# A change to a kernel

A Trainium2 kernel in Tile for eight cores. Each change is traced through the code before it is run; then its result is given, and at the end why.

## The inputs

From the reference program:

~~~python
D_MODEL = 1024
BATCH = 1
SEQ = 1024
DEPTH = 2
N_META = 16
BLOCK = 128
META_PAD = BLOCK - N_META
RMS_EPS = 1e-6
NEG_INF = -1e30
LRU_WIDTH = D_MODEL // 2
LRU_HEADS = 8
LRU_BLOCK_W = LRU_WIDTH // LRU_HEADS
CONV_W = 4
LRU_C = 8.0
ATT_HEADS = 8
ATT_KV_HEADS = 2
ATT_HEAD_DIM = 64
WINDOW = 128
ROPE_THETA = 500000.0
ROT_DIM = ATT_HEAD_DIM // 4
Q_WIDTH = ATT_HEADS * ATT_HEAD_DIM
KV_WIDTH = ATT_KV_HEADS * ATT_HEAD_DIM
AB_IN_WIDTH = 2 * LRU_WIDTH + Q_WIDTH + 2 * KV_WIDTH
AB_OUT_WIDTH = LRU_WIDTH + Q_WIDTH
SPLIT_AB = (LRU_WIDTH, 2 * LRU_WIDTH, 2 * LRU_WIDTH + Q_WIDTH, 2 * LRU_WIDTH + Q_WIDTH + KV_WIDTH)
RET_HEADS = 4
RET_QK_DIM = D_MODEL // RET_HEADS
RET_V_DIM = 2 * D_MODEL // RET_HEADS
RET_THETA = 10000.0
RET_IN_WIDTH = 6 * D_MODEL
SPLIT_RET = (D_MODEL, 2 * D_MODEL, 4 * D_MODEL)
D_FF = -(-8 * D_MODEL // (3 * 256)) * 256
kernel_name = 'hybrid_rglru_swa_retention_block'
F32 = jnp.float32
~~~

The reference program's inputs, by name, type and shape, before any split over the cores:

~~~text
x: bfloat16 [1, 1024, 1024]
meta_tokens: bfloat16 [16, 1024]
mix_norm_ab: bfloat16 [1, 1024]
ab_w_in: bfloat16 [1, 1024, 1792]
lru_conv_w: bfloat16 [1, 4, 512]
lru_conv_b: bfloat16 [1, 512]
lru_w_a: bfloat16 [1, 8, 64, 64]
lru_b_a: bfloat16 [1, 8, 64]
lru_w_i: bfloat16 [1, 8, 64, 64]
lru_b_i: bfloat16 [1, 8, 64]
lru_lambda: bfloat16 [1, 512]
q_norm: bfloat16 [1, 64]
k_norm: bfloat16 [1, 64]
attn_sinks: bfloat16 [1, 8]
ab_w_out: bfloat16 [1, 1024, 1024]
mix_norm_ret: bfloat16 [1, 1024]
ret_w_in: bfloat16 [1, 1024, 6144]
ret_w_out: bfloat16 [1, 2048, 1024]
ffn_norm: bfloat16 [2, 1024]
ffn_w_gu: bfloat16 [2, 1024, 5632]
ffn_w_down: bfloat16 [2, 2816, 1024]
~~~

## The kernel

This version passes the check below. Parts that the changes do not touch are left out, as marked.

~~~python
from contextlib import ExitStack
import numpy as np
import ml_dtypes
import concourse.bass as bass
import concourse.tile as tile
from concourse import mybir
from concourse.kernels.custom_comms.mesh import (
    tile_mesh_allgather_device,
    tile_mesh_alltoall_device,
)
BF = mybir.dt.bfloat16
F32 = mybir.dt.float32
ACT = mybir.ActivationFunctionType
ALU = mybir.AluOpType
AX = mybir.AxisListType
GROUPS = [list(range(8))]
EPS = 1e-6
T = 1040
OWN = 130
NPBF = ml_dtypes.bfloat16
def input_shard_spec():
    return {}
def _tables():
# ... lines 24 to 27 left out
    for b in range(9):
        rows = np.arange(16) if b == 0 else np.arange(128)
        p = rows if b == 0 else 16 + 128 * (b - 1) + rows
        c, s = np.cos(ang[p]), np.sin(ang[p])
        att[rows, b, 0] = np.concatenate([c, c], -1)
        att[rows, b, 1] = np.concatenate([-s, s], -1)
    f_ret = 10000.0 ** (-np.arange(128) / 128.0)
    ang = f_ret[:, None] * np.concatenate([pos[16:], pos[:16]])[None, :]
    tp = np.concatenate([pos[16:], pos[:16]]) - 520.0
    c, s = np.cos(ang), np.sin(ang)
    ret = np.zeros((4, 128, 2, 2, T), np.float64)
    for h in range(4):
        lg = np.log1p(-(2.0 ** (-5.0 - h)))
        dq = np.exp(lg * tp)
        dk = np.exp(-lg * tp) / 16.0
        ret[h, :, 0, 0], ret[h, :, 0, 1] = c * dq, s * dq
        ret[h, :, 1, 0], ret[h, :, 1, 1] = c * dk, s * dk
    j = np.arange(128)
    cst = np.zeros((128, 512), np.float32)
    cst[:, 0:128] = np.eye(128)
    cst[:, 128:256] = np.where(j[None, :] > j[:, None], 0.0, -1e30)
    cst[:, 256:384] = np.where(j[None, :] <= j[:, None], 0.0, -1e30)
    cst[:, 384:512] = j[:, None] <= j[None, :]
    return att, ret.astype(NPBF), cst.astype(NPBF)
def kernel(tc, ins, outs):
    nc = tc.nc
    att_np, ret_np, cst_np = _tables()
    att_d = nc.inline_tensor(att_np, name="att_tab")
    ret_d = nc.inline_tensor(ret_np, name="ret_tab")
    cst_d = nc.inline_tensor(cst_np, name="cst_tab")
    pid = nc.sync.partition_id()
    pg = nc.gpsimd.partition_id()
    pa = nc.scalar.partition_id()
    es = ExitStack()
    with es:
        _body(tc, nc, ins, outs, att_d, ret_d, cst_d, pid, pg, pa, es)
def _body(tc, nc, ins, outs, att_d, ret_d, cst_d, pid, pg, pa, es):
    es.enter_context(nc.allow_non_contiguous_dma(reason="small parameter loads"))
    cp = es.enter_context(tc.sbuf_pool(name="const", bufs=1))
    wp = es.enter_context(tc.sbuf_pool(name="wring", bufs=1))
    ap = es.enter_context(tc.sbuf_pool(name="act", bufs=1))
    ph0 = ExitStack()
    p0 = ph0.enter_context(tc.sbuf_pool(name="ph0", bufs=1, side="right"))
    pp0 = ph0.enter_context(tc.psum_pool(name="psph0", bufs=1))
    x = ins["x"]
    mt = ins["meta_tokens"]
    wi = ins["ab_w_in"]
    cst = cp.tile([128, 512], BF, name="cst")
    nc.sync.dma_start(cst[:], cst_d[:, :])
    ident, mask, caus = cst[:, 0:128], cst[:, 128:384], cst[:, 384:512]
    wab = p0.tile([128, 8, 320], BF, name="wab")
    kv = pa // 4
    def pload(name, src):
        t = cp.tile([128, 8], BF, name=name + "_b")
        nc.scalar.dma_start(t[:], src.rearrange("(k p) -> p k", p=128))
        return t
    def pconv(name, t):
        f = cp.tile([128, 8], F32, name=name)
        nc.vector.tensor_copy(f[:], t[:])
        return f
    g_ab_b = pload("g_ab", ins["mix_norm_ab"][0, :])
    xm = p0.tile([19, 1024], BF, name="xm")
    nc.sync.dma_start(xm[0:16], mt[:, :])
    nc.sync.dma_start(xm[16:19], x[0, 509:512, :])
    ORDER = (1, 5, 2, 6, 3, 7, 4, 8)
    x_sb = {}
    for b in ORDER:
        x_sb[b] = p0.tile([128, 1024], BF, name="x_sb", tag="x_sb", bufs=4)
    def load_x(b):
        nc.sync.dma_start(x_sb[b][:], x[0, (b - 1) * 128:b * 128, :])
    for (o, off) in ((128, pa * 64 + 1024), (192, kv * 64 + 1536), (256, kv * 64 + 1664),
# ... lines 99 to 103 left out
    qkg_b = cp.tile([128, 128], BF, name="qkg_b")
    nc.sync.dma_start(qkg_b[:, 0:64], ins["q_norm"][0, :].partition_broadcast(128))
    nc.sync.dma_start(qkg_b[:, 64:128], ins["k_norm"][0, :].partition_broadcast(128))
    att_t = p0.tile([128, 9, 2, 16], F32, name="att_t")
    nc.sync.dma_start(att_t[:], att_d[:, :, :, :])
    vec_b = cp.tile([128, 9], BF, name="vec_b")
    wbd = cp.tile([128, 2, 128], BF, name="wbd")
# ... lines 111 to 121 left out
    for b in ORDER[2:]:
        load_x(b)
    g_f0_b = pload("g_f0", ins["ffn_norm"][0, :])
    g_rt_b = pload("g_rt", ins["mix_norm_ret"][0, :])
    g_f1_b = pload("g_f1", ins["ffn_norm"][1, :])
    xo = p0.tile([128, 1024], BF, name="xo")
    nc.sync.dma_start(xo[:], x[0, bass.ds(pid * 128, 128), :])
    xom = p0.tile([2, 1024], BF, name="xom")
    nc.sync.dma_start(xom[:], mt[bass.ds(pid * 2, 2), :])
    def wchunk():
        return wp.tile([128, 4096], BF, name="wchunk", tag="w8", bufs=13)
    ab_out = []
    wo = ins["ab_w_out"]
    for c in range(2):
        t = wchunk()
        v = t[:].rearrange("p (r n) -> p r n", r=4)
        nc.sync.dma_start(v[0:64], wo[0, c * 256:(c + 1) * 256, :].rearrange("(r p) n -> p r n", p=64))
        nc.sync.dma_start(v[64:128], wo[0, 512 + c * 256:512 + (c + 1) * 256, :].rearrange("(r p) n -> p r n", p=64))
        ab_out.append(v)
    def load_ffn(l):
        gu, dn = [], []
        src = ins["ffn_w_gu"][l].rearrange("(k p) n -> p k n", p=128)
        for c in range(11):
            t = wchunk()
            v = t[:].rearrange("p (k n) -> p k n", k=8)
            nc.sync.dma_start(v[:, :, 0:256], src[:, :, c * 256:(c + 1) * 256])
            nc.sync.dma_start(v[:, :, 256:512], src[:, :, 2816 + c * 256:2816 + (c + 1) * 256])
            gu.append(v)
        src = ins["ffn_w_down"][l].rearrange("(k p) n -> p k n", p=128)
        for c in range(6):
            t = wchunk()
            n = 4 if c < 5 else 2
            v = t[:].rearrange("p (k n) -> p k n", k=4)
            for i in range(0, n, 2):
                nc.sync.dma_start(v[:, i:i + 2], src[:, c * 4 + i:c * 4 + i + 2, :])
            dn.append(v)
        return gu, dn
    gu0, dn0 = load_ffn(0)
    rw = ins["ret_w_in"][0].rearrange("(k p) n -> p k n", p=128)
    hd = pid // 2
    rot = cp.tile([128, 2, 2, T], BF, name="rot")
    nc.sync.dma_start(rot[:], ret_d[bass.ds(hd, 1), :, :, :, :].rearrange("o p a b t -> p (o a) b t"))
    wqk = wchunk()[:].rearrange("p (k n) -> p k n", k=8)
    nc.sync.dma_start(wqk[:, :, 0:256], rw[:, :, bass.ds(hd * 256, 256)])
    nc.sync.dma_start(wqk[:, :, 256:512], rw[:, :, bass.ds(hd * 256 + 1024, 256)])
    wv = wchunk()[:].rearrange("p (k n) -> p k n", k=8)
    nc.sync.dma_start(wv[:, :, 0:256], rw[:, :, bass.ds(pid * 256 + 2048, 256)])
    wg = []
    for c in range(4):
        v = wchunk()[:].rearrange("p (k n) -> p k n", k=8)
        for i in range(2):
            nc.sync.dma_start(v[:, 4 * i:4 * i + 4], rw[:, 4 * i:4 * i + 4, 4096 + c * 512:4096 + (c + 1) * 512])
        wg.append(v)
    wro = []
    rsrc = ins["ret_w_out"][0].rearrange("(k p) n -> p k n", p=128)
    for c in range(4):
        v = wchunk()[:].rearrange("p (k n) -> p k n", k=4)
        for i in range(0, 4, 2):
            nc.sync.dma_start(v[:, i:i + 2], rsrc[:, c * 4 + i:c * 4 + i + 2, :])
        wro.append(v)
    gu1, dn1 = load_ffn(1)
    g_ab = pconv("g_ab", g_ab_b)
    W = p0.tile([128, 8, 448], BF, name="W")
    for k in range(8):
        nc.vector.tensor_scalar(W[:, k, 128:320], wab[:, k, 128:320], g_ab[:, k:k + 1], None, ALU.mult)
    for k in range(8):
        nc.vector.scalar_tensor_tensor(W[:, k, 320:448], wab[:, k, 128:256], g_ab[:, k:k + 1], W[:, k, 128:256], ALU.mult, ALU.subtract)
    for k in range(8):
        nc.gpsimd.tensor_scalar(W[:, k, 0:128], wab[:, k, 0:128], g_ab[:, k:k + 1], None, ALU.mult)
    qkg = cp.tile([128, 128], F32, name="qkg")
    nc.vector.tensor_copy(qkg[:], qkg_b[:])
    idf = cp.tile([128, 128], F32, name="idf")
    nc.vector.tensor_copy(idf[:], ident)
    ones = cp.tile([128, 128], BF, name="ones")
    nc.vector.memset(ones[:], 1.0)
    mhalf = cp.tile([128, 8], F32, name="mhalf")
    nc.vector.memset(mhalf[:], -0.5)
    eps_t = cp.tile([128, 1], F32, name="eps_t")
    nc.vector.memset(eps_t[:], EPS)
    vec = cp.tile([128, 9], F32, name="vec")
    hb = cp.tile([128, 2], F32, name="hb")
    nsink = cp.tile([128, 1], F32, name="nsink")
    sp = cp.tile([128, 8], F32, name="sp")
    ch = cp.tile([128, 2], F32, name="ch")
    dg = cp.tile([128, 4, 128], BF, name="dg")
    def params():
        nc.vector.tensor_copy(vec[:], vec_b[:])
        nc.vector.tensor_scalar(hb[:], vec[:, 1:3], 0.5, None, ALU.mult)
# ... lines 210 to 226 left out
    NL = 528
    y = ap.tile([128, 8, OWN], BF, name="y")
    hT = ap.tile([128, 8, OWN], F32, name="hT")
    xr = p0.tile([128, 3 + NL], BF, name="xr")
    nc.gpsimd.memset(xr[:, 0:19], 0.0)
    gb = p0.tile([128, NL], F32, name="gb", tag="gbhs")
    v_sb = p0.tile([128, 9, 64], BF, name="v_sb")
    qT = p0.tile([64, T], F32, name="qT")
    kT = p0.tile([64, T], F32, name="kT")
    xT = p0.tile([128, 9, 8, 128], BF, name="xT")
    xc = p0.tile([128, NL], BF, name="xc")
    th_a = p0.tile([128, NL], F32, name="th_a")
    th_i = p0.tile([128, NL], BF, name="th_i")
    a_t = p0.tile([128, NL], F32, name="a_t")
    m_t = p0.tile([128, NL], F32, name="m_t")
    gel = p0.tile([128, NL], BF, name="gel")
    def pst(shape, dt=F32, tag="pt", bufs=2):
        return pp0.tile(shape, dt, name="psb", tag=tag, bufs=bufs)
    def project(blocks, P):
        nb = len(blocks)
        b0 = blocks[0][0]
        qk = p0.tile([128, 2, 2, 64], F32, name="qk", tag="qk", bufs=2)
        st = p0.tile([128, 2, 2], F32, name="st", tag="st%d" % b0)
        for bi, (b, src) in enumerate(blocks):
            junk = p0.tile([128, 1024], BF, name="junk", tag="junk", bufs=1)
# ... lines 252 to 265 left out
        Q = P if b0 else 16
        n2 = nb * 2
        qf = qk[0:Q, 0:nb].rearrange("p b a d -> p (b a) d")
        sq = p0.tile([128, 4, 64], F32, name="sq", tag="sq", bufs=2)
        qr = p0.tile([128, 4], F32, name="qr", tag="qr", bufs=2)
# ... lines 271 to 276 left out
        r2 = p0.tile([128, 2, 2, 16], F32, name="r2", tag="r2", bufs=2)
        qv = qk[0:Q, 0:nb]
        bstep = 1 if nb == 1 else blocks[1][0] - b0
        def tab(i, lo, hi):
            t = att_t[0:Q, b0:b0 + (nb - 1) * bstep + 1:bstep, i, lo:hi]
            return t.unsqueeze(2).to_broadcast([Q, nb, 2, hi - lo])
# ... lines 283 to 299 left out
        for bi, (b, src) in enumerate(blocks):
# ... lines 301 to 303 left out
        rb = p0.tile([128, 2, 128], F32, name="rb", tag="rb", bufs=2)
# ... lines 305 to 315 left out
    def scores(blocks):
        nb = len(blocks)
        meta = blocks[0] == 0
        P = 16 if meta else 128
        asm = p0.tile([128, 5, 2], F32, name="asm", tag="asm", bufs=3)
        p_t = p0.tile([128, 2, 272], BF, name="p_t", tag="p_t", bufs=2)
        S, Ws = [], []
        for i, b in enumerate(blocks):
# ... lines 324 to 326 left out
            if meta:
                W_ = 16
                nc.tensor.matmul(sps[0:16, 0:16], ident[0:16, 0:16], mask[0:16, 128:144], start=True, stop=False, skip_group_check=True)
                nc.tensor.matmul(sps[0:16, 0:16], qT[:, 0:16], kT[:, 0:16], start=False, stop=True, skip_group_check=True)
            else:
                m0 = 128 if b == 1 else 0
                k0 = q0 if b == 1 else q0 - 128
                W_ = 16 + 256 - m0
# ... lines 335 to 342 left out
        A = asm[0:P, :, 0:nb]
# ... lines 344 to 349 left out
    def values(state):
        blocks, Ws, p_t = state
        nb = len(blocks)
        meta = blocks[0] == 0
        P = 16 if meta else 128
        pT = p0.tile([128, 2, 2, 128], BF, name="pT", tag="pT", bufs=2)
        pTm = p0.tile([16, 2, 128], BF, name="pTm", tag="pTm", bufs=2)
# ... lines 357 to 380 left out
    def lru(c0, c1):
        n = c1 - c0
        pt = pst([128, 512])
# ... lines 384 to 396 left out
        w0 = p0.tile([128, 272], F32, name="w0", tag="w0", bufs=1)
        for (p_, d0) in (((0, 64), c0), ((64, 128), max(c0, 16))):
# ... lines 399 to 405 left out
            nc.gpsimd.tensor_tensor(gel[sl, d0:c1], u_, g_, ALU.mult)
    def xblk(b):
        return (b, x_sb[b][:])
    project([(0, xm[:, :])], 19)
    params()
    project([xblk(1), xblk(5)], 128)
    s0 = scores([0])
# ... lines 413 to 428 left out
    hs = p0.tile([128, NL], F32, name="hs", tag="gbhs")
# ... lines 430 to 432 left out
    h0e = p0.tile([128, 1], F32, name="h0e")
# ... lines 434 to 446 left out
    for k in range(8):
        nc.tensor.transpose(tp[:, k, 0:2], xom[:, k * 128:(k + 1) * 128], ident[0:2, 0:2])
    nc.vector.tensor_copy(hT[:, :, 128:130], tp[:, :, 0:2])
    yall = ap.tile([128, 8, OWN], BF, name="yall")
    tile_mesh_alltoall_device(tc, yall[:], y[:], replica_groups=GROUPS)
    ph0.close()
    p1 = es.enter_context(tc.sbuf_pool(name="ph1", bufs=1, side="right", reuse_waits="tile"))
    pp = es.enter_context(tc.psum_pool(name="psph1", bufs=1))
    def ps(shape, dt=F32, tag="ps", bufs=7):
        return pp.tile(shape, dt, name="psb", tag=tag, bufs=bufs)
    g_f0, g_rt, g_f1 = pconv("g_f0", g_f0_b), pconv("g_rt", g_rt_b), pconv("g_f1", g_f1_b)
    sqt = p1.tile([128, 8, OWN], BF, name="sqt")
    def residual(d, pt, n, scale, gain, hg):
        if scale is not None:
            tmp = p1.tile([128, OWN], F32, name="rtmp", tag="rtmp", bufs=2)
            nc.vector.tensor_tensor(tmp[:, 0:n], pt, scale[:, 0:n], ALU.mult)
            nc.vector.tensor_tensor(hT[:, d, 0:n], hT[:, d, 0:n], tmp[:, 0:n], ALU.add)
        else:
            nc.vector.tensor_tensor(hT[:, d, 0:n], hT[:, d, 0:n], pt, ALU.add)
        nc.scalar.mul(hg[:, d, 0:n], hT[:, d, 0:n], gain[:, d:d + 1])
        nc.scalar.activation(sqt[:, d, 0:n], hT[:, d, 0:n], ACT.Square)
    def rstd(n, name):
        pt = ps([128, 512])
        for k in range(8):
            nc.tensor.matmul(pt[:, 0:n], ones[:], sqt[:, k, 0:n], start=(k == 0), stop=(k == 7))
        rs = p1.tile([128, OWN], F32, name=name)
        nc.scalar.activation(rs[:, 0:n], pt[:, 0:n], ACT.Sqrt, scale=1.0 / 1024, bias=eps_t[:])
        nc.vector.reciprocal(rs[:, 0:n], rs[:, 0:n])
        return rs
    def hidden(hg, rsf, gu, n):
        hid = p1.tile([128, 22, OWN], BF, name="hid", tag="hid", bufs=1)
        rs = None
        for c in range(11):
            pgt, put = ps([128, 2, 256]), ps([128, 2, 256])
            for (dst, o) in ((pgt, 0), (put, 256)):
                for i in range(2):
                    for k in range(8):
                        nc.tensor.matmul(dst[:, i, 0:n], gu[c][:, k, o + i * 128:o + (i + 1) * 128], hg[:, k, 0:n], start=(k == 0), stop=(k == 7))
            if rs is None:
                rs = rsf()
            gs = p1.tile([128, 2, OWN], F32, name="gs", tag="gsr", bufs=2)
            nc.vector.tensor_tensor(gs[:, :, 0:n], pgt[:, :, 0:n], rs[:, 0:n].unsqueeze(1).to_broadcast([128, 2, n]), ALU.mult)
            sg = p1.tile([128, 2, OWN], BF, name="sg", tag="sg", bufs=2)
            nc.scalar.activation(sg[:, :, 0:n], gs[:, :, 0:n], ACT.Silu)
            nc.vector.tensor_tensor(hid[:, 2 * c:2 * c + 2, 0:n], sg[:, :, 0:n], put[:, :, 0:n], ALU.mult)
        return hid, rs
    hg0 = p1.tile([128, 8, OWN], BF, name="hg0", tag="hg0")
    for d in range(8):
        pt = ps([128, 512])
        for r in range(8):
            nc.tensor.matmul(pt[:, 0:OWN], ab_out[r // 4][:, r % 4, d * 128:(d + 1) * 128], yall[:, r, :], start=(r == 0), stop=(r == 7))
        residual(d, pt[:, 0:OWN], OWN, None, g_f0, hg0)
    hid, rs0 = hidden(hg0, lambda: rstd(OWN, "rs0"), gu0, OWN)
    hgr = p1.tile([128, 8, OWN], BF, name="hgr")
    hall = [p1.tile([128, 8, 2, OWN], BF, name="hall%d" % i, tag="big%d" % i) for i in range(4)]
    for d in range(8):
        pt = ps([128, 512])
        for k in range(22):
            nc.tensor.matmul(pt[:, 0:OWN], dn0[k // 4][:, k % 4, d * 128:(d + 1) * 128], hid[:, k, :], start=(k == 0), stop=(k == 21))
        residual(d, pt[:, 0:OWN], OWN, rs0, g_rt, hgr)
        if d % 2 == 1:
            tile_mesh_allgather_device(tc, hall[d // 2][:].rearrange("p r k t -> p r (k t)"),
                                       hgr[:, d - 1:d + 1, :].rearrange("p k t -> p (k t)"),
                                       "R p f -> S p R f", replica_groups=GROUPS)
    rsr = rstd(OWN, "rsr")
    rall = p1.tile([128, 8, OWN], F32, name="rall", tag="tA")
    tile_mesh_allgather_device(tc, rall[:], rsr[:], "R p f -> S p R f", replica_groups=GROUPS)
    hm = p1.tile([128, 8, 16], BF, name="hm")
    for i in range(4):
        nc.vector.tensor_copy(hm[:, 2 * i:2 * i + 2].rearrange("p k (r t) -> p r k t", t=2), hall[i][:, :, :, 128:130])
    sgT = p1.tile([128, 16, 128], BF, name="sgT")
    def gate(c):
        pt = ps([128, 4, 128])
        for i in range(4):
            for k in range(8):
                nc.tensor.matmul(pt[:, i, :], wg[c][:, k, i * 128:(i + 1) * 128], hgr[:, k, 0:128], start=(k == 0), stop=(k == 7))
        gs = p1.tile([128, 4, 128], F32, name="gsr", tag="gsr", bufs=2)
        nc.vector.tensor_tensor(gs[:], pt[:], rsr[:, 0:128].unsqueeze(1).to_broadcast([128, 4, 128]), ALU.mult)
        nc.scalar.activation(sgT[:, c * 4:c * 4 + 4, :], gs[:], ACT.Silu)
    gate(0)
    gate(1)
    rx = rall[:, :, 0:128]
    rm = rall[:, :, 128:130]
    r2x = p1.tile([128, 8, OWN], F32, name="r2x", tag="tB")
    nc.vector.tensor_tensor(r2x[:], rall[:], rall[:], ALU.mult)
    for a in range(2):
        src = rall if a == 0 else r2x
        for i in range(2):
            nc.vector.tensor_tensor(rot[:, a, i, 0:1024].rearrange("p (r t) -> p r t", r=8), rot[:, a, i, 0:1024].rearrange("p (r t) -> p r t", r=8), src[:, :, 0:128], ALU.mult)
            nc.vector.tensor_tensor(rot[:, a, i, 1024:T].rearrange("p (r t) -> p r t", r=8), rot[:, a, i, 1024:T].rearrange("p (r t) -> p r t", r=8), src[:, :, 128:130], ALU.mult)
    qkr = p1.tile([128, 2, 2, T], BF, name="qkr")
    for (s0, ns, d0, n) in ((0, 8, 1024, 16), (0, 4, 0, 512), (4, 4, 512, 512)):
        for a in range(2):
            raw = p1.tile([128, 2, 512], BF, name="raw", tag="raw", bufs=2)
            for hh in range(2):
                pt = ps([128, 512])
                for k in range(8):
                    nc.tensor.matmul(pt[:, 0:n], wqk[:, k, a * 256 + hh * 128:a * 256 + (hh + 1) * 128],
                                     hm[:, k, :] if n == 16 else hall[k // 2][:, s0:s0 + ns, k % 2, 0:128], start=(k == 0), stop=(k == 7))
                nc.scalar.copy(raw[:, hh, 0:n], pt[:, 0:n])
            u = p1.tile([128, 2, 512], BF, name="u", tag="u", bufs=2)
            cs, sn = rot[:, a, 0, d0:d0 + n], rot[:, a, 1, d0:d0 + n]
            q1, q2 = raw[:, 0, 0:n], raw[:, 1, 0:n]
            nc.vector.tensor_tensor(u[:, 0, 0:n], q2, sn, ALU.mult)
            nc.vector.tensor_tensor(u[:, 1, 0:n], q1, sn, ALU.mult)
            nc.vector.tensor_tensor(q1, q1, cs, ALU.mult)
            nc.vector.tensor_tensor(q2, q2, cs, ALU.mult)
            nc.vector.tensor_tensor(qkr[:, a, 0, d0:d0 + n], q1, u[:, 0, 0:n], ALU.subtract)
            nc.vector.tensor_tensor(qkr[:, a, 1, d0:d0 + n], q2, u[:, 1, 0:n], ALU.add)
    vr = p1.tile([128, 9, 256], BF, name="vr", tag="tC")
    kt = p1.tile([128, 9, 2, 128], BF, name="kt", tag="tD")
    for c in range(9):
        P = 16 if c == 0 else 128
        d0 = 1024 if c == 0 else (c - 1) * 128
        pt = ps([128, 512])
        for k in range(8):
            lh = hm[:, k, :] if c == 0 else hall[k // 2][:, c - 1, k % 2, 0:128]
            nc.tensor.matmul(pt[0:P, 0:256], lh, wv[:, k, 0:256], start=(k == 0), stop=(k == 7))
        nc.scalar.copy(vr[0:P, c, :], pt[0:P, 0:256])
        tk = ps([128, 2, 128], BF)
        for hh in range(2):
            nc.tensor.transpose(tk[0:P, hh, :], qkr[:, 1, hh, d0:d0 + P], ident)
        nc.scalar.copy(kt[0:P, c], tk[0:P])
    ot = p1.tile([128, 8, 2, 128], BF, name="ot", tag="tB")
    stp = pp.tile([128, 2, 256], F32, name="stp", tag="st", bufs=1)
    for c in range(9):
        P = 16 if c == 0 else 128
        d0 = 1024 if c == 0 else (c - 1) * 128
        if c > 0:
            stb = p1.tile([128, 2, 256], BF, name="stb", tag="stb", bufs=2)
            nc.scalar.copy(stb[:], stp[:])
            sp_ = ps([128, 512])
            for hh in range(2):
                nc.tensor.matmul(sp_[:, 0:128], qkr[:, 1, hh, d0:d0 + 128], qkr[:, 0, hh, d0:d0 + 128], start=(hh == 0), stop=(hh == 1))
            sT = p1.tile([128, 128], BF, name="sT", tag="sT", bufs=2)
# ... lines 582 to 592 left out
    oall = p1.tile([128, 8, 2, 128], BF, name="oall", tag="tA")
# ... lines 594 to 596 left out
    so = p1.tile([128, 16, 128], BF, name="so", tag="tC")
    og = p1.tile([128, 16, 128], BF, name="og", tag="tD")
# ... lines 599 to 601 left out
    pt = ps([128, 4, 128])
# ... lines 603 to 605 left out
    rh = p1.tile([128, 4, 128], F32, name="rh")
    nc.scalar.activation(rh[:], pt[:], ACT.Sqrt, scale=1.0 / 512, bias=eps_t[:])
    nc.vector.reciprocal(rh[:], rh[:])
    rb = p1.tile([128, 4, 128], BF, name="rb")
    nc.vector.tensor_copy(rb[:], rh[:])
    for h in range(4):
        nc.vector.tensor_tensor(og[:, 4 * h:4 * h + 4, :], og[:, 4 * h:4 * h + 4, :], rb[:, h, :].unsqueeze(1).to_broadcast([128, 4, 128]), ALU.mult)
    hg1 = p1.tile([128, 8, OWN], BF, name="hg1", tag="hg0")
    for d in range(8):
        pt = ps([128, 512])
        for k in range(16):
            nc.tensor.matmul(pt[:, 0:128], wro[k // 4][:, k % 4, d * 128:(d + 1) * 128], og[:, k, :], start=(k == 0), stop=(k == 15))
        residual(d, pt[:, 0:128], 128, None, g_f1, hg1)
    hid, rs1 = hidden(hg1, lambda: rstd(128, "rs1"), gu1, 128)
    rtok = p1.tile([128, 1], F32, name="rtok")
    pt = ps([128, 512])
    for k in range(8):
        nc.tensor.matmul(pt[:, 0:1], sqt[:, k, 0:128], ones[:, 0:1], start=(k == 0), stop=(k == 7))
    nc.vector.tensor_scalar(rtok[:], pt[:, 0:1], 1.0 / 1024, EPS, ALU.mult, ALU.add)
    nc.gpsimd.tensor_tensor(rtok[:], rtok[:], mhalf[:, 0:1], ALU.pow)
    htok = p1.tile([128, 1024], F32, name="htok", tag="tB")
    for q in range(2):
        pt = ps([128, 512])
        for i in range(4):
            nc.tensor.transpose(pt[:, i * 128:(i + 1) * 128], hT[:, q * 4 + i, 0:128], idf[:])
        nc.scalar.copy(htok[:, q * 512:(q + 1) * 512], pt[:])
    res = p1.tile([128, 1024], BF, name="res")
    NQ = 4
    w = 1024 // NQ
    for q in range(NQ):
        pt = ps([128, 512])
        for k in range(22):
            nc.tensor.matmul(pt[:, 0:w], hid[:, k, 0:128], dn1[k // 4][:, k % 4, q * w:(q + 1) * w], start=(k == 0), stop=(k == 21))
        nc.vector.scalar_tensor_tensor(res[:, q * w:(q + 1) * w], pt[:, 0:w], rtok[:], htok[:, q * w:(q + 1) * w], ALU.mult, ALU.add)
        ro = p1.tile([128, 8, w], BF, name="ro%d" % q, tag="big%d" % q)
        tile_mesh_allgather_device(tc, ro[:], res[:, q * w:(q + 1) * w], "R p f -> S p R f", replica_groups=GROUPS)
        nc.sync.dma_start(outs[0][0, :, q * w:(q + 1) * w].rearrange("(r p) n -> p r n", p=128), ro[:])
~~~

## The check

Each version is built for the chip and then run in the instruction-level simulator with its race detector on. The run must end, and the outputs must be finite and agree with the reference within bounds. A version can fail by a data race, a semaphore race, a deadlock, NaN or inf, wrong values, a read of memory that it has not written, or a refusal by the build. The simulator fills memory that was never written with NaN and refuses most reads of bytes that still belong to an earlier tile. Tile gives a tile its slot at its first write; tiles of one tag take their slots in the order in which the code first writes them, while other ready work may be reordered; a deadlock over slots is found when the kernel is built.

## Change 1, to the kernel above

~~~diff
--- before.py
+++ after.py
@@ -7,6 +7,13 @@
 from concourse.kernels.custom_comms.mesh import (
     tile_mesh_allgather_device,
     tile_mesh_alltoall_device,
+)
+from concourse.kernels.custom_comms.operand import DstId, remote_transfer
+from concourse.libnrt import (
+    TRN2_NUM_CORES_PER_NODE as NODE,
+    PhysicalAddress,
+    get_dma_mask_from_physical,
+    logical_to_physical_core_id,
 )
 BF = mybir.dt.bfloat16
 F32 = mybir.dt.float32
@@ -35,13 +42,13 @@
     ang = f_ret[:, None] * np.concatenate([pos[16:], pos[:16]])[None, :]
     tp = np.concatenate([pos[16:], pos[:16]]) - 520.0
     c, s = np.cos(ang), np.sin(ang)
-    ret = np.zeros((4, 128, 2, 2, T), np.float64)
+    ret = np.zeros((8, 128, 2, T), np.float64)
     for h in range(4):
         lg = np.log1p(-(2.0 ** (-5.0 - h)))
         dq = np.exp(lg * tp)
         dk = np.exp(-lg * tp) / 16.0
-        ret[h, :, 0, 0], ret[h, :, 0, 1] = c * dq, s * dq
-        ret[h, :, 1, 0], ret[h, :, 1, 1] = c * dk, s * dk
+        ret[2 * h, :, 0], ret[2 * h, :, 1] = c * dq, s * dq
+        ret[2 * h + 1, :, 0], ret[2 * h + 1, :, 1] = c * dk, s * dk
     j = np.arange(128)
     cst = np.zeros((128, 512), np.float32)
     cst[:, 0:128] = np.eye(128)
@@ -61,6 +68,37 @@
     es = ExitStack()
     with es:
         _body(tc, nc, ins, outs, att_d, ret_d, cst_d, pid, pg, pa, es)
+def _peers(n_sends, logical, phys_of, ranks):
+    me = phys_of[logical]
+    out, taken, per = [], 0, 16 // n_sends
+    for r in ranks:
+        dst = phys_of[logical - logical % 8 + r]
+        free = get_dma_mask_from_physical(me, dst) & ~taken
+        mask = sum(1 << e for e in [e for e in range(16) if free >> e & 1][:per])
+        assert bin(mask).count("1") == per
+        taken |= mask
+        out.append((dst, mask))
+    return out
+def _pair_send(tc, out, in_, slots=None):
+    table = {}
+    for parity in (0, 1):
+        phys_of = [logical_to_physical_core_id(l, parity, trn_type="TRN2") for l in range(NODE)]
+        for l in range(NODE):
+            ranks = [(l % 8) ^ 1] + ([l % 8] if slots else [])
+            table[parity, phys_of[l]] = (l % 2, _peers(len(ranks), l, phys_of, ranks))
+    alike = all(table[0, p] == table[1, p] for p in range(NODE))
+    n_eng = 16
+    with tc.collective(replica_groups=GROUPS, shared_outs=[out], sems=1, alternate_barrier_sems=True) as cc:
+        for arm in tc.SwitchCoreId([mybir.EngineType.Pool], n=NODE if alike else 4 * NODE):
+            par, sends = table[arm.node_id_4 & 1, arm.pa.phys]
+            dst = slots(par) if slots else out
+            transfers = []
+            for phys, mask in sends:
+                pa = PhysicalAddress.from_phys(phys)
+                transfers.append(remote_transfer(dst_ids=[DstId(rid=pa.rid, pnc=pa.pnc)], dma_engine_mask=mask,
+                                                 remote_sem=cc.sems[0].sem, src=in_, dst=dst))
+            cc.remote_dma_fused(transfers)
+        cc.wait_inc(cc.sems[0], 8 * 2 if slots else n_eng, acquire=[out])
 def _body(tc, nc, ins, outs, att_d, ret_d, cst_d, pid, pg, pa, es):
     es.enter_context(nc.allow_non_contiguous_dma(reason="small parameter loads"))
     cp = es.enter_context(tc.sbuf_pool(name="const", bufs=1))
@@ -128,58 +166,80 @@
     nc.sync.dma_start(xo[:], x[0, bass.ds(pid * 128, 128), :])
     xom = p0.tile([2, 1024], BF, name="xom")
     nc.sync.dma_start(xom[:], mt[bass.ds(pid * 2, 2), :])
-    def wchunk():
-        return wp.tile([128, 4096], BF, name="wchunk", tag="w8", bufs=13)
-    ab_out = []
+    f = pid % 2
+    hd = pid // 2
+    RING = 12
+    loads = []
+    def chunk(fill):
+        box = []
+        def go():
+            t = wp.tile([128, 4096], BF, name="wchunk", tag="w8", bufs=RING)
+            box.append(fill(t))
+        loads.append(go)
+        return box
+    def pump(n=1):
+        for _ in range(n):
+            if loads:
+                loads.pop(0)()
     wo = ins["ab_w_out"]
-    for c in range(2):
-        t = wchunk()
-        v = t[:].rearrange("p (r n) -> p r n", r=4)
-        nc.sync.dma_start(v[0:64], wo[0, c * 256:(c + 1) * 256, :].rearrange("(r p) n -> p r n", p=64))
-        nc.sync.dma_start(v[64:128], wo[0, 512 + c * 256:512 + (c + 1) * 256, :].rearrange("(r p) n -> p r n", p=64))
-        ab_out.append(v)
-    def load_ffn(l):
-        gu, dn = [], []
-        src = ins["ffn_w_gu"][l].rearrange("(k p) n -> p k n", p=128)
-        for c in range(11):
-            t = wchunk()
-            v = t[:].rearrange("p (k n) -> p k n", k=8)
-            nc.sync.dma_start(v[:, :, 0:256], src[:, :, c * 256:(c + 1) * 256])
-            nc.sync.dma_start(v[:, :, 256:512], src[:, :, 2816 + c * 256:2816 + (c + 1) * 256])
-            gu.append(v)
-        src = ins["ffn_w_down"][l].rearrange("(k p) n -> p k n", p=128)
-        for c in range(6):
-            t = wchunk()
-            n = 4 if c < 5 else 2
+    def f_out(c):
+        def fill(t):
+            v = t[:].rearrange("p (r n) -> p r n", r=4)
+            nc.sync.dma_start(v[0:64], wo[0, c * 256:(c + 1) * 256, :].rearrange("(r p) n -> p r n", p=64))
+            nc.sync.dma_start(v[64:128], wo[0, 512 + c * 256:512 + (c + 1) * 256, :].rearrange("(r p) n -> p r n", p=64))
+            return v
+        return fill
+    def f_gu(l, c):
+        def fill(t):
+            n = 256 if c < 5 else 128
+            v = t[:, 0:16 * n].rearrange("p (k n) -> p k n", k=8)
+            src = ins["ffn_w_gu"][l].rearrange("(k p) n -> p k n", p=128)
+            for i in range(2):
+                nc.sync.dma_start(v[:, :, i * n:(i + 1) * n], src[:, :, bass.ds(f * 1408 + (i * 2816 + c * 256), n)])
+            return v
+        return fill
+    def f_dn(l, c):
+        def fill(t):
+            n = 4 if c < 2 else 3
             v = t[:].rearrange("p (k n) -> p k n", k=4)
             for i in range(0, n, 2):
-                nc.sync.dma_start(v[:, i:i + 2], src[:, c * 4 + i:c * 4 + i + 2, :])
-            dn.append(v)
-        return gu, dn
-    gu0, dn0 = load_ffn(0)
+                m = min(2, n - i)
+                nc.sync.dma_start(v[:, i:i + m], ins["ffn_w_down"][l, bass.ds(f * 1408 + (c * 4 + i) * 128, m * 128), :].rearrange("(k p) n -> p k n", p=128))
+            return v
+        return fill
     rw = ins["ret_w_in"][0].rearrange("(k p) n -> p k n", p=128)
-    hd = pid // 2
-    rot = cp.tile([128, 2, 2, T], BF, name="rot")
-    nc.sync.dma_start(rot[:], ret_d[bass.ds(hd, 1), :, :, :, :].rearrange("o p a b t -> p (o a) b t"))
-    wqk = wchunk()[:].rearrange("p (k n) -> p k n", k=8)
-    nc.sync.dma_start(wqk[:, :, 0:256], rw[:, :, bass.ds(hd * 256, 256)])
-    nc.sync.dma_start(wqk[:, :, 256:512], rw[:, :, bass.ds(hd * 256 + 1024, 256)])
-    wv = wchunk()[:].rearrange("p (k n) -> p k n", k=8)
-    nc.sync.dma_start(wv[:, :, 0:256], rw[:, :, bass.ds(pid * 256 + 2048, 256)])
-    wg = []
-    for c in range(4):
-        v = wchunk()[:].rearrange("p (k n) -> p k n", k=8)
-        for i in range(2):
-            nc.sync.dma_start(v[:, 4 * i:4 * i + 4], rw[:, 4 * i:4 * i + 4, 4096 + c * 512:4096 + (c + 1) * 512])
-        wg.append(v)
-    wro = []
+    def f_qkv(t):
+        v = t[:].rearrange("p (k n) -> p k n", k=8)
+        nc.sync.dma_start(v[:, :, 0:256], rw[:, :, bass.ds(hd * 256 + f * 1024, 256)])
+        nc.sync.dma_start(v[:, :, 256:512], rw[:, :, bass.ds(pid * 256 + 2048, 256)])
+        return v
+    def f_g(c):
+        def fill(t):
+            v = t[:].rearrange("p (k n) -> p k n", k=8)
+            for i in range(2):
+                nc.sync.dma_start(v[:, 4 * i:4 * i + 4], rw[:, 4 * i:4 * i + 4, 4096 + c * 512:4096 + (c + 1) * 512])
+            return v
+        return fill
     rsrc = ins["ret_w_out"][0].rearrange("(k p) n -> p k n", p=128)
-    for c in range(4):
-        v = wchunk()[:].rearrange("p (k n) -> p k n", k=4)
-        for i in range(0, 4, 2):
-            nc.sync.dma_start(v[:, i:i + 2], rsrc[:, c * 4 + i:c * 4 + i + 2, :])
-        wro.append(v)
-    gu1, dn1 = load_ffn(1)
+    def f_ro(c):
+        def fill(t):
+            v = t[:].rearrange("p (k n) -> p k n", k=4)
+            for i in range(0, 4, 2):
+                nc.sync.dma_start(v[:, i:i + 2], rsrc[:, c * 4 + i:c * 4 + i + 2, :])
+            return v
+        return fill
+    ab_out = [chunk(f_out(c)) for c in range(2)]
+    gu0 = [chunk(f_gu(0, c)) for c in range(6)]
+    dn0 = [chunk(f_dn(0, c)) for c in range(3)]
+    wg01 = [chunk(f_g(c)) for c in range(2)]
+    wqkv = chunk(f_qkv)
+    wg = wg01 + [chunk(f_g(c)) for c in range(2, 4)]
+    wro = [chunk(f_ro(c)) for c in range(4)]
+    gu1 = [chunk(f_gu(1, c)) for c in range(6)]
+    dn1 = [chunk(f_dn(1, c)) for c in range(3)]
+    rot = cp.tile([128, 2, T], BF, name="rot")
+    pump(RING)
+    nc.sync.dma_start(rot[:], ret_d[bass.ds(pid, 1), :, :, :].rearrange("o p b t -> p (o b) t"))
     g_ab = pconv("g_ab", g_ab_b)
     W = p0.tile([128, 8, 448], BF, name="W")
     for k in range(8):
@@ -455,6 +515,10 @@
     def ps(shape, dt=F32, tag="ps", bufs=7):
         return pp.tile(shape, dt, name="psb", tag=tag, bufs=bufs)
     g_f0, g_rt, g_f1 = pconv("g_f0", g_f0_b), pconv("g_rt", g_rt_b), pconv("g_f1", g_f1_b)
+    hns = p1.tile([128, 8, OWN], BF, name="hns")
+    hnr = p1.tile([128, 8, OWN], BF, name="hnr")
+    snd = p1.tile([128, 8, OWN], F32, name="snd")
+    rcv = p1.tile([128, 8, OWN], F32, name="rcv")
     sqt = p1.tile([128, 8, OWN], BF, name="sqt")
     def residual(d, pt, n, scale, gain, hg):
         if scale is not None:
@@ -473,36 +537,60 @@
         nc.scalar.activation(rs[:, 0:n], pt[:, 0:n], ACT.Sqrt, scale=1.0 / 1024, bias=eps_t[:])
         nc.vector.reciprocal(rs[:, 0:n], rs[:, 0:n])
         return rs
-    def hidden(hg, rsf, gu, n):
-        hid = p1.tile([128, 22, OWN], BF, name="hid", tag="hid", bufs=1)
+    def swiglu_up(hg, hn, rsf, send, gu, n):
+        hid = p1.tile([128, 2, 11, OWN], BF, name="hid", tag="hid", bufs=1)
         rs = None
-        for c in range(11):
-            pgt, put = ps([128, 2, 256]), ps([128, 2, 256])
-            for (dst, o) in ((pgt, 0), (put, 256)):
-                for i in range(2):
-                    for k in range(8):
-                        nc.tensor.matmul(dst[:, i, 0:n], gu[c][:, k, o + i * 128:o + (i + 1) * 128], hg[:, k, 0:n], start=(k == 0), stop=(k == 7))
-            if rs is None:
-                rs = rsf()
-            gs = p1.tile([128, 2, OWN], F32, name="gs", tag="gsr", bufs=2)
-            nc.vector.tensor_tensor(gs[:, :, 0:n], pgt[:, :, 0:n], rs[:, 0:n].unsqueeze(1).to_broadcast([128, 2, n]), ALU.mult)
-            sg = p1.tile([128, 2, OWN], BF, name="sg", tag="sg", bufs=2)
-            nc.scalar.activation(sg[:, :, 0:n], gs[:, :, 0:n], ACT.Silu)
-            nc.vector.tensor_tensor(hid[:, 2 * c:2 * c + 2, 0:n], sg[:, :, 0:n], put[:, :, 0:n], ALU.mult)
+        for s in range(2):
+            src = hg if s == 0 else hn
+            for c in range(6):
+                nb = 2 if c < 5 else 1
+                w = gu[c][0]
+                pgt, put = ps([128, 2, 256]), ps([128, 2, 256])
+                for (dst, o) in ((pgt, 0), (put, nb * 128)):
+                    for i in range(nb):
+                        for k in range(8):
+                            nc.tensor.matmul(dst[:, i, 0:n], w[:, k, o + i * 128:o + (i + 1) * 128], src[:, k, 0:n], start=(k == 0), stop=(k == 7))
+                if rs is None:
+                    rs = rsf()
+                    send(rs)
+                sg = p1.tile([128, 2, OWN], BF, name="sg", tag="sg", bufs=2)
+                if s == 0:
+                    gs = p1.tile([128, 2, OWN], F32, name="gs", tag="gsr", bufs=2)
+                    nc.vector.tensor_tensor(gs[:, 0:nb, 0:n], pgt[:, 0:nb, 0:n], rs[:, 0:n].unsqueeze(1).to_broadcast([128, nb, n]), ALU.mult)
+                    nc.scalar.activation(sg[:, 0:nb, 0:n], gs[:, 0:nb, 0:n], ACT.Silu)
+                else:
+                    nc.scalar.activation(sg[:, 0:nb, 0:n], pgt[:, 0:nb, 0:n], ACT.Silu)
+                    pump()
+                nc.vector.tensor_tensor(hid[:, s, 2 * c:2 * c + nb, 0:n], sg[:, 0:nb, 0:n], put[:, 0:nb, 0:n], ALU.mult)
         return hid, rs
+    def sender(gain, hnr, n):
+        def send(rs):
+            for d in range(8):
+                nc.vector.scalar_tensor_tensor(hns[:, d, 0:n], hT[:, d, 0:n], gain[:, d:d + 1], rs[:, 0:n], ALU.mult, ALU.mult)
+            _pair_send(tc, hnr[:], hns[:])
+        return send
     hg0 = p1.tile([128, 8, OWN], BF, name="hg0", tag="hg0")
     for d in range(8):
         pt = ps([128, 512])
         for r in range(8):
-            nc.tensor.matmul(pt[:, 0:OWN], ab_out[r // 4][:, r % 4, d * 128:(d + 1) * 128], yall[:, r, :], start=(r == 0), stop=(r == 7))
+            nc.tensor.matmul(pt[:, 0:OWN], ab_out[r // 4][0][:, r % 4, d * 128:(d + 1) * 128], yall[:, r, :], start=(r == 0), stop=(r == 7))
         residual(d, pt[:, 0:OWN], OWN, None, g_f0, hg0)
-    hid, rs0 = hidden(hg0, lambda: rstd(OWN, "rs0"), gu0, OWN)
+    pump(2)
+    hid, rs0 = swiglu_up(hg0, hnr, lambda: rstd(OWN, "rs0"), sender(g_f0, hnr, OWN), gu0, OWN)
+    for d in range(8):
+        pt = ps([128, 512])
+        for k in range(11):
+            nc.tensor.matmul(pt[:, 0:OWN], dn0[k // 4][0][:, k % 4, d * 128:(d + 1) * 128], hid[:, 1, k, :], start=(k == 0), stop=(k == 10))
+        nc.scalar.copy(snd[:, d, :], pt[:, 0:OWN])
+        if d % 4 == 3:
+            _pair_send(tc, rcv[:, d - 3:d + 1, :], snd[:, d - 3:d + 1, :])
     hgr = p1.tile([128, 8, OWN], BF, name="hgr")
     hall = [p1.tile([128, 8, 2, OWN], BF, name="hall%d" % i, tag="big%d" % i) for i in range(4)]
     for d in range(8):
         pt = ps([128, 512])
-        for k in range(22):
-            nc.tensor.matmul(pt[:, 0:OWN], dn0[k // 4][:, k % 4, d * 128:(d + 1) * 128], hid[:, k, :], start=(k == 0), stop=(k == 21))
+        for k in range(11):
+            nc.tensor.matmul(pt[:, 0:OWN], dn0[k // 4][0][:, k % 4, d * 128:(d + 1) * 128], hid[:, 0, k, :], start=(k == 0), stop=(k == 10))
+        nc.vector.tensor_tensor(hT[:, d, :], hT[:, d, :], rcv[:, d, :], ALU.add)
         residual(d, pt[:, 0:OWN], OWN, rs0, g_rt, hgr)
         if d % 2 == 1:
             tile_mesh_allgather_device(tc, hall[d // 2][:].rearrange("p r k t -> p r (k t)"),
@@ -511,6 +599,7 @@
     rsr = rstd(OWN, "rsr")
     rall = p1.tile([128, 8, OWN], F32, name="rall", tag="tA")
     tile_mesh_allgather_device(tc, rall[:], rsr[:], "R p f -> S p R f", replica_groups=GROUPS)
+    pump(3)
     hm = p1.tile([128, 8, 16], BF, name="hm")
     for i in range(4):
         nc.vector.tensor_copy(hm[:, 2 * i:2 * i + 2].rearrange("p k (r t) -> p r k t", t=2), hall[i][:, :, :, 128:130])
@@ -519,54 +608,64 @@
         pt = ps([128, 4, 128])
         for i in range(4):
             for k in range(8):
-                nc.tensor.matmul(pt[:, i, :], wg[c][:, k, i * 128:(i + 1) * 128], hgr[:, k, 0:128], start=(k == 0), stop=(k == 7))
+                nc.tensor.matmul(pt[:, i, :], wg[c][0][:, k, i * 128:(i + 1) * 128], hgr[:, k, 0:128], start=(k == 0), stop=(k == 7))
         gs = p1.tile([128, 4, 128], F32, name="gsr", tag="gsr", bufs=2)
         nc.vector.tensor_tensor(gs[:], pt[:], rsr[:, 0:128].unsqueeze(1).to_broadcast([128, 4, 128]), ALU.mult)
         nc.scalar.activation(sgT[:, c * 4:c * 4 + 4, :], gs[:], ACT.Silu)
+        pump()
     gate(0)
     gate(1)
-    rx = rall[:, :, 0:128]
-    rm = rall[:, :, 128:130]
-    r2x = p1.tile([128, 8, OWN], F32, name="r2x", tag="tB")
-    nc.vector.tensor_tensor(r2x[:], rall[:], rall[:], ALU.mult)
-    for a in range(2):
-        src = rall if a == 0 else r2x
-        for i in range(2):
-            nc.vector.tensor_tensor(rot[:, a, i, 0:1024].rearrange("p (r t) -> p r t", r=8), rot[:, a, i, 0:1024].rearrange("p (r t) -> p r t", r=8), src[:, :, 0:128], ALU.mult)
-            nc.vector.tensor_tensor(rot[:, a, i, 1024:T].rearrange("p (r t) -> p r t", r=8), rot[:, a, i, 1024:T].rearrange("p (r t) -> p r t", r=8), src[:, :, 128:130], ALU.mult)
+    rm = p1.tile([128, 16], F32, name="rm")
+    nc.vector.tensor_copy(rm[:].rearrange("p (r t) -> p r t", t=2), rall[:, :, 128:130])
+    for i in range(2):
+        nc.vector.tensor_tensor(rot[:, i, 0:1024].rearrange("p (r t) -> p r t", r=8), rot[:, i, 0:1024].rearrange("p (r t) -> p r t", r=8), rall[:, :, 0:128], ALU.mult)
+        nc.vector.tensor_tensor(rot[:, i, 1024:T], rot[:, i, 1024:T], rm[:], ALU.mult)
+    prt = ps([128, 512])
+    nc.tensor.matmul(prt[0:16, 0:1], rm[0:1, :], idf[0:1, 0:1], start=True, stop=True)
+    for s in range(8):
+        nc.tensor.matmul(prt[:, 1 + s:2 + s], rall[0:1, s, 0:128], idf[0:1, 0:1], start=True, stop=True)
+    rt = p1.tile([128, 9], F32, name="rt")
+    nc.vector.tensor_copy(rt[:, 1:9], prt[:, 1:9])
+    nc.vector.tensor_copy(rt[0:16, 0:1], prt[0:16, 0:1])
+    qkm = p1.tile([128, 2, T], BF, name="qkm")
     qkr = p1.tile([128, 2, 2, T], BF, name="qkr")
+    wqk = wqkv[0]
     for (s0, ns, d0, n) in ((0, 8, 1024, 16), (0, 4, 0, 512), (4, 4, 512, 512)):
-        for a in range(2):
-            raw = p1.tile([128, 2, 512], BF, name="raw", tag="raw", bufs=2)
-            for hh in range(2):
-                pt = ps([128, 512])
-                for k in range(8):
-                    nc.tensor.matmul(pt[:, 0:n], wqk[:, k, a * 256 + hh * 128:a * 256 + (hh + 1) * 128],
-                                     hm[:, k, :] if n == 16 else hall[k // 2][:, s0:s0 + ns, k % 2, 0:128], start=(k == 0), stop=(k == 7))
-                nc.scalar.copy(raw[:, hh, 0:n], pt[:, 0:n])
-            u = p1.tile([128, 2, 512], BF, name="u", tag="u", bufs=2)
-            cs, sn = rot[:, a, 0, d0:d0 + n], rot[:, a, 1, d0:d0 + n]
-            q1, q2 = raw[:, 0, 0:n], raw[:, 1, 0:n]
-            nc.vector.tensor_tensor(u[:, 0, 0:n], q2, sn, ALU.mult)
-            nc.vector.tensor_tensor(u[:, 1, 0:n], q1, sn, ALU.mult)
-            nc.vector.tensor_tensor(q1, q1, cs, ALU.mult)
-            nc.vector.tensor_tensor(q2, q2, cs, ALU.mult)
-            nc.vector.tensor_tensor(qkr[:, a, 0, d0:d0 + n], q1, u[:, 0, 0:n], ALU.subtract)
-            nc.vector.tensor_tensor(qkr[:, a, 1, d0:d0 + n], q2, u[:, 1, 0:n], ALU.add)
+        raw = p1.tile([128, 2, 512], BF, name="raw", tag="raw", bufs=2)
+        for hh in range(2):
+            pt = ps([128, 512])
+            for k in range(8):
+                nc.tensor.matmul(pt[:, 0:n], wqk[:, k, hh * 128:(hh + 1) * 128],
+                                 hm[:, k, :] if n == 16 else hall[k // 2][:, s0:s0 + ns, k % 2, 0:128], start=(k == 0), stop=(k == 7))
+            nc.scalar.copy(raw[:, hh, 0:n], pt[:, 0:n])
+        u = p1.tile([128, 2, 512], BF, name="u", tag="u", bufs=1)
+        cs, sn = rot[:, 0, d0:d0 + n], rot[:, 1, d0:d0 + n]
+        q1, q2 = raw[:, 0, 0:n], raw[:, 1, 0:n]
+        nc.vector.tensor_tensor(u[:, 0, 0:n], q2, sn, ALU.mult)
+        nc.vector.tensor_tensor(u[:, 1, 0:n], q1, sn, ALU.mult)
+        nc.vector.tensor_tensor(q1, q1, cs, ALU.mult)
+        nc.vector.tensor_tensor(q2, q2, cs, ALU.mult)
+        nc.vector.tensor_tensor(qkm[:, 0, d0:d0 + n], q1, u[:, 0, 0:n], ALU.subtract)
+        nc.vector.tensor_tensor(qkm[:, 1, d0:d0 + n], q2, u[:, 1, 0:n], ALU.add)
+    _pair_send(tc, qkr[:].rearrange("p a b t -> p (a b t)"), qkm[:].rearrange("p b t -> p (b t)"),
+               slots=lambda par: qkr[:, par].rearrange("p b t -> p (b t)"))
     vr = p1.tile([128, 9, 256], BF, name="vr", tag="tC")
-    kt = p1.tile([128, 9, 2, 128], BF, name="kt", tag="tD")
     for c in range(9):
         P = 16 if c == 0 else 128
-        d0 = 1024 if c == 0 else (c - 1) * 128
         pt = ps([128, 512])
         for k in range(8):
             lh = hm[:, k, :] if c == 0 else hall[k // 2][:, c - 1, k % 2, 0:128]
-            nc.tensor.matmul(pt[0:P, 0:256], lh, wv[:, k, 0:256], start=(k == 0), stop=(k == 7))
-        nc.scalar.copy(vr[0:P, c, :], pt[0:P, 0:256])
+            nc.tensor.matmul(pt[0:P, 0:256], lh, wqk[:, k, 256:512], start=(k == 0), stop=(k == 7))
+        nc.scalar.mul(vr[0:P, c, :], pt[0:P, 0:256], rt[0:P, c:c + 1])
+    pump()
+    kt = p1.tile([128, 9, 2, 128], BF, name="kt", tag="tD")
+    for c in range(8):
+        P = 16 if c == 0 else 128
+        d0 = 1024 if c == 0 else (c - 1) * 128
         tk = ps([128, 2, 128], BF)
         for hh in range(2):
             nc.tensor.transpose(tk[0:P, hh, :], qkr[:, 1, hh, d0:d0 + P], ident)
-        nc.scalar.copy(kt[0:P, c], tk[0:P])
+        nc.vector.tensor_copy(kt[0:P, c], tk[0:P])
     ot = p1.tile([128, 8, 2, 128], BF, name="ot", tag="tB")
     stp = pp.tile([128, 2, 256], F32, name="stp", tag="st", bufs=1)
     for c in range(9):
@@ -614,9 +713,10 @@
     for d in range(8):
         pt = ps([128, 512])
         for k in range(16):
-            nc.tensor.matmul(pt[:, 0:128], wro[k // 4][:, k % 4, d * 128:(d + 1) * 128], og[:, k, :], start=(k == 0), stop=(k == 15))
+            nc.tensor.matmul(pt[:, 0:128], wro[k // 4][0][:, k % 4, d * 128:(d + 1) * 128], og[:, k, :], start=(k == 0), stop=(k == 15))
         residual(d, pt[:, 0:128], 128, None, g_f1, hg1)
-    hid, rs1 = hidden(hg1, lambda: rstd(128, "rs1"), gu1, 128)
+    pump(4)
+    hid, rs1 = swiglu_up(hg1, hnr, lambda: rstd(128, "rs1"), sender(g_f1, hnr, 128), gu1, 128)
     rtok = p1.tile([128, 1], F32, name="rtok")
     pt = ps([128, 512])
     for k in range(8):
@@ -629,13 +729,22 @@
         for i in range(4):
             nc.tensor.transpose(pt[:, i * 128:(i + 1) * 128], hT[:, q * 4 + i, 0:128], idf[:])
         nc.scalar.copy(htok[:, q * 512:(q + 1) * 512], pt[:])
+    snd = snd[:].rearrange("p k t -> p (k t)")
+    rcv = rcv[:].rearrange("p k t -> p (k t)")
+    for q in range(2):
+        pt = ps([128, 512])
+        for k in range(11):
+            nc.tensor.matmul(pt[:], hid[:, 1, k, 0:128], dn1[k // 4][0][:, k % 4, q * 512:(q + 1) * 512], start=(k == 0), stop=(k == 10))
+        nc.scalar.copy(snd[:, q * 512:(q + 1) * 512], pt[:])
+        _pair_send(tc, rcv[:, q * 512:(q + 1) * 512], snd[:, q * 512:(q + 1) * 512])
     res = p1.tile([128, 1024], BF, name="res")
     NQ = 4
     w = 1024 // NQ
     for q in range(NQ):
         pt = ps([128, 512])
-        for k in range(22):
-            nc.tensor.matmul(pt[:, 0:w], hid[:, k, 0:128], dn1[k // 4][:, k % 4, q * w:(q + 1) * w], start=(k == 0), stop=(k == 21))
+        for k in range(11):
+            nc.tensor.matmul(pt[:, 0:w], hid[:, 0, k, 0:128], dn1[k // 4][0][:, k % 4, q * w:(q + 1) * w], start=(k == 0), stop=(k == 10))
+        nc.vector.tensor_tensor(htok[:, q * w:(q + 1) * w], htok[:, q * w:(q + 1) * w], rcv[:, q * w:(q + 1) * w], ALU.add)
         nc.vector.scalar_tensor_tensor(res[:, q * w:(q + 1) * w], pt[:, 0:w], rtok[:], htok[:, q * w:(q + 1) * w], ALU.mult, ALU.add)
         ro = p1.tile([128, 8, w], BF, name="ro%d" % q, tag="big%d" % q)
         tile_mesh_allgather_device(tc, ro[:], res[:, q * w:(q + 1) * w], "R p f -> S p R f", replica_groups=GROUPS)
~~~

### Trace

1. Hunks in order.
- Imports: `remote_transfer`, `DstId` and core-id helpers.
- `_tables`: `ret` goes from `(4,128,2,2,T)` to `(8,128,2,T)`, row 2h for q and row 2h+1 for k.
- New `_peers` and `_pair_send`: engine masks, one semaphore, a 16-way count, arms on Pool.
- Weight loads become closures in `loads`; tag `w8` goes from 13 slots to 12; `rot` is halved.
- ph1 gains `hns`, `hnr`, `snd`, `rcv`.
- `hidden` becomes `swiglu_up`: half the features, own tokens (s=0) then the partner's (s=1).
- Down projection 0 is split, with `rcv` added to `hT`.
- `pump` calls are added in several places.
- Retention: `r2x` goes; `rm`, `rt`, `qkm` arrive; `u` has one buffer; `qkr` is filled by a send; the `kt` loop runs 8 trips.
- The tail adds the partner's half to `htok`.

2. Does the ring deadlock, or is a box read while empty? Load order is ab_out 0-1, gu0 2-7, dn0 8-10, wg0 11, wg1 12, wqkv 13, wg2-3 14-15, wro 16-19, gu1 20-25, dn1 26-28: 29 in all. `pump(RING)` fills 0-11. `pump(2)` follows the last ab_out matmul, so 12 and 13 take freed slots. In s=1, c=0, `pump()` comes after the last use of `gu0[0]`: load 14. At c=5 it is load 19. After down 0, `pump(3)` puts 20-22 in dn0's slots. `gate(0)` frees wg0 for 23 and `gate(1)` frees wg1 for 24. The pump after the `vr` loop puts 25 behind wqkv's last reader. Gates 2 and 3 are called in lines left out; they would load 26 and 27. `pump(4)` supplies the rest, even without them. Every box is filled before its `[0]`, and every reused slot's readers are written earlier. No cycle appears.

3. Weight shapes. For c<5, n=256 and the view is 8 x 512; for c=5, n=128 and the view is 8 x 256. `put` starts at `nb * 128`, which is 256 or 128, matching `i * n`. The last gate/up column is 1408+2816+1280+128 = 5632, which is 2 x 2816. Down chunks hold 4, 4, 3 blocks, so k=10 reads chunk 2, row 2, loaded by the i=2, m=1 trip. The closures bind `f` and `hd` late; no printed line of `_body` rebinds them.

4. FFN arithmetic. s=0 applies `rs` to the gate only, and `residual` multiplies the down result by `rs`, so both factors occur once. s=1 reads `hnr`, the partner's hT x gain x rs, and needs no scale afterwards. The result goes back through `snd` to `rcv`, and `hT += rcv` precedes `residual`. `sender` reads `hT` before that update. In layer 1, n=128, yet all 130 columns of `hns` are sent; columns 128-129 were written in layer 0. The tail gives `htok + rcv + pt * rtok`, once each.

5. The send counts. One target gives `per` = 16 and a wait of 16. With `slots`, two targets give 8 engines each; a core receives 8 from itself and 8 from its partner: 16. Each sender writes `qkr[:, par]`, even into q and odd into k, so the slots are disjoint and both are filled before the wait ends. `_peers` asserts that enough engines are free; the Trainium skill does not say which masks the helper returns, so that stays a residual build risk.

6. Can a partner write `hnr`, `rcv` or `qkr` too early, in reused ph0 space or while being read? The region is `tc.collective(... shared_outs=[out] ...)`, naming the destination and carrying barrier semaphores, and readers follow `acquire=[out]`. The builder's internals are unseen. For the sources, `hns` and the first half of `snd` are rewritten only after several all-core exchanges, and those rewrites depend on data received in them. The Trainium skill's warning about two DMAs sharing one semaphore applies here: the q and k increments do share one, but the wait is for the full 16, so no partial count is trusted.

7. Retention scaling. q gets table x r, k gets table x r where r squared stood, and v now gets r through `rt`: the same product. `rm` flattens (r t) as `hm` does. `prt` column 0 takes [1,16] by [1,1], and columns 1-8 take [1,128] by [1,1]; all operands are fp32 in SBUF. Each `start=True` clears written-bits of the bank but not data, as the Trainium skill's PSUM page states; no column accumulates again, so column 0 survives. Rows 16-127 of `rt` column 0 stay unwritten, but `rt[0:P, c:c+1]` reads 16 there.

8. `kt` column 8 has no writer now. Does the state loop read it at c=8? The state before chunk 8 needs the keys of chunks 0-7 only; the score matmul takes chunk 8 from `qkr`. Lines 582-592, which update the state, are left out. The algorithm does not require column 8; an unguarded update would read unwritten bytes.

9. PSUM: 7 `ps` banks plus `stp` make 8, unchanged. `prt` is read promptly, and each `pgt`/`put` pair plus `rstd` needs three slots.

10. SBUF, bytes per partition, padded to 32. wring: 12 x 8192 = 98304. Printed const: cst 1024, gains 256, qkg_b 256, vec_b 32, wbd 512, rot 4160, qkg/idf/ones 1280, small vectors 256, dg 1024: 8800. act: 8320.
ph1: sqt 2080, hns/hnr 4160, snd/rcv 8320, rtmp 1088, three rs 1632, hid 5728, gsr 4096, sg 1088, hg0/hgr 4160, big 16640, tA 4160, hm 256, sgT 4096, rm/rt 128, tB 4096, qkm 4160, qkr 8320, raw 4096, u 2048, tC/tD 9216, stb 2048, sT 512, rh/rb 3072, rtok 32, res 2048: 97280.
The sum is 212704 against about 212,800, a margin of about 100. Growth over the old version is 12480+128+4160-8192-4160-2048-64 = 2304. Any further tile in the omitted lines could overflow; the visible ones there continue existing tags. ph0 coexists with a smaller ring and `rot`, so it shrinks by 12352. It fits by the printed lines, barely.

11. Operand legality: the new scalar copies read PSUM and write fp32 or bf16 SBUF; Pool touches no PSUM; the partition slices 0:1, 0:16 and 0:128 all start at 0. `snd` and `rcv` are rebound to flat 1040-column views only after their earlier uses.

12. Weighing: no certain fault was found. Riskiest is the remotely written `qkr`, closed by `cc.wait_inc(cc.sems[0], 8 * 2 if slots else n_eng, acquire=[out])`. The open risks are the margin of about 100 bytes (a build refusal), the unseen read of `kt` column 8, and the mask assertion. A pass is the likelier forecast.

Verdict before the run: it passes the check (chance of passing: 69 in 100).

### Result

The version passed the check.

## Why change 1 passed

A near version read memory that it had not written, or went out of bounds:

~~~text
concourse.bass_interp.WorkerFailure: Worker process crashed during simulation: 1 (exit code 1), 2 (exit code 1), 3 (exit code 1), 4 (exit code 1), 5 (exit code 1), 6 (exit code 1), 7 (exit code 1), 8 (exit code 1)
Worker 1 raised RuntimeError: Attempt to read data for sbuf tensor hns_3294 (id: 235) accessed memory that's potentially conflicting with
- hns_1262 (line 564, id: 141)
~~~

From that version to this one:

~~~diff
--- before.py
+++ after.py
@@ -169,5 +169,5 @@
     f = pid % 2
     hd = pid // 2
-    RING = 13
+    RING = 12
     loads = []
     def chunk(fill):
@@ -516,4 +516,8 @@
         return pp.tile(shape, dt, name="psb", tag=tag, bufs=bufs)
     g_f0, g_rt, g_f1 = pconv("g_f0", g_f0_b), pconv("g_rt", g_rt_b), pconv("g_f1", g_f1_b)
+    hns = p1.tile([128, 8, OWN], BF, name="hns")
+    hnr = p1.tile([128, 8, OWN], BF, name="hnr")
+    snd = p1.tile([128, 8, OWN], F32, name="snd")
+    rcv = p1.tile([128, 8, OWN], F32, name="rcv")
     sqt = p1.tile([128, 8, OWN], BF, name="sqt")
     def residual(d, pt, n, scale, gain, hg):
@@ -562,5 +566,4 @@
     def sender(gain, hnr, n):
         def send(rs):
-            hns = p1.tile([128, 8, OWN], BF, name="hns", tag="hns")
             for d in range(8):
                 nc.vector.scalar_tensor_tensor(hns[:, d, 0:n], hT[:, d, 0:n], gain[:, d:d + 1], rs[:, 0:n], ALU.mult, ALU.mult)
@@ -574,8 +577,5 @@
         residual(d, pt[:, 0:OWN], OWN, None, g_f0, hg0)
     pump(2)
-    hnr = p1.tile([128, 8, OWN], BF, name="hnr", tag="hnr")
     hid, rs0 = swiglu_up(hg0, hnr, lambda: rstd(OWN, "rs0"), sender(g_f0, hnr, OWN), gu0, OWN)
-    snd = p1.tile([128, 8, OWN], F32, name="snd", tag="snd")
-    rcv = p1.tile([128, 8, OWN], F32, name="rcv", tag="tC")
     for d in range(8):
         pt = ps([128, 512])
@@ -628,5 +628,5 @@
     nc.vector.tensor_copy(rt[:, 1:9], prt[:, 1:9])
     nc.vector.tensor_copy(rt[0:16, 0:1], prt[0:16, 0:1])
-    qkm = p1.tile([128, 2, T], BF, name="qkm", tag="snd")
+    qkm = p1.tile([128, 2, T], BF, name="qkm")
     qkr = p1.tile([128, 2, 2, T], BF, name="qkr")
     wqk = wqkv[0]
@@ -717,5 +717,4 @@
         residual(d, pt[:, 0:128], 128, None, g_f1, hg1)
     pump(4)
-    hnr = p1.tile([128, 8, OWN], BF, name="hnr", tag="hnr")
     hid, rs1 = swiglu_up(hg1, hnr, lambda: rstd(128, "rs1"), sender(g_f1, hnr, 128), gu1, 128)
     rtok = p1.tile([128, 1], F32, name="rtok")
@@ -731,6 +730,6 @@
             nc.tensor.transpose(pt[:, i * 128:(i + 1) * 128], hT[:, q * 4 + i, 0:128], idf[:])
         nc.scalar.copy(htok[:, q * 512:(q + 1) * 512], pt[:])
-    snd = p1.tile([128, 1024], F32, name="snd1", tag="snd")
-    rcv = p1.tile([128, 1024], F32, name="rcv1", tag="tC")
+    snd = snd[:].rearrange("p k t -> p (k t)")
+    rcv = rcv[:].rearrange("p k t -> p (k t)")
     for q in range(2):
         pt = ps([128, 512])
~~~

The forecast of a pass holds. It could most easily have broken at the second send of `hns`. `sender(g_f1, hnr, 128)` writes only `hns[:, d, 0:n]` with n = 128, yet `_pair_send(tc, hnr[:], hns[:])` reads all 130 columns of each of the 8 blocks. Columns 128 and 129 are therefore read without being written in that call.

What keeps this right is `hns = p1.tile([128, 8, OWN], BF, name="hns")`, allocated once outside the sender. Layer 0 called it with n = `OWN` = 130, so those two columns hold that same tile's layer-0 values. They are finite, and layer 1 uses only columns 0:128 of what arrives in `hnr`.

The near version made a new tile inside `send`, with `tag="hns"` in a pool of `bufs=1`. The layer-1 tile took the layer-0 tile's slot and wrote 128 of 130 columns. The message names both: `hns_3294` read memory conflicting with `hns_1262`. The rule comes from the check: bytes not yet written by the new tile still belong to the earlier one. `RING = 12` and the other moved tiles do not bear on that message.

On a chip the near version would likely carry two stale columns that layer 1 does not use; not run.

The trace in hindsight. Step 4 decided it: "columns 128-129 were written in layer 0" is the fact whose loss broke the near version, although the step did not single out the one-time allocation as the protection.

Step 6 is too narrow in "the first half of `snd`": the tail writes flat columns 0 to 1023 of 1040, so nearly all of both layer-0 send sources is rewritten. Its conclusion about the intervening exchanges still stands.

Step 10 recounts to 212704 bytes and a margin of about 100 bytes. The pass settles the build-space doubt, the `kt` column 8 doubt of step 8 for the simulator, and the mask assertion of step 5. Steps 2 and 8 leaned on left-out lines and said so.

To carry over. When a send passes a whole tile but its writer fills only `0:n`, check who wrote the remaining columns of that same tile; moving the allocation into a function called again with a smaller n removes the earlier writer.
